# A change to a kernel

A Trainium2 kernel in raw Bass. Each change is traced through the code before it is run; then its result is given, and at the end why.

## The inputs

From the reference program:

~~~python
D_MODEL = 2048
BATCH = 1
SEQ = 256
DEPTH = 1
N_MEM = 256
D_MIX = 2 * D_MODEL
D_SSD = D_MIX // 2
D_SC = D_MIX - D_SSD
SSD_HEADDIM = 64
SSD_HEADS = D_SSD // SSD_HEADDIM
SSD_GROUPS = 4
SSD_STATE = 128
SSD_CONV = 4
SSD_CHUNK = 256
D_XBC = D_SSD + 2 * SSD_GROUPS * SSD_STATE
DT_MIN = 1e-3
DT_MAX = 1e-1
SC_CONV = 3
SC_GROUPS = 16
XA_HEADS = 4
XA_HEADDIM = 128
D_XA = XA_HEADS * XA_HEADDIM
D_FF = ((8 * D_MODEL + 3 * 256 - 1) // (3 * 256)) * 256
NORM_EPS = 1e-5
D_IN_PROJ = D_SSD + D_XBC + SSD_HEADS + 3 * D_SC
IN_SPLITS = [D_SSD,
             D_SSD + D_XBC,
             D_SSD + D_XBC + SSD_HEADS,
             D_SSD + D_XBC + SSD_HEADS + D_SC,
             D_SSD + D_XBC + SSD_HEADS + 2 * D_SC]
CHUNK = 64
Q_BLOCK = 128
HEAD_DIM = 64
N_HEADS_DIFF = D_MODEL // (4 * HEAD_DIM)
N_HEADS_SB = D_MODEL // (4 * HEAD_DIM)
N_HEADS_CH = D_MODEL // (4 * HEAD_DIM)
DIFF_WIDTH = N_HEADS_DIFF * 2 * HEAD_DIM
SB_WIDTH = N_HEADS_SB * HEAD_DIM
def setup_inputs(seed=0):
    out = dict(first_inputs(seed))
    for name, value in second_inputs(seed + 1).items():
        if name != "x":
            out[name + "_2"] = value
    return out
def setup_inputs(seed=0):
    import zlib
    import numpy as np
    out = dict(_drawn_inputs(seed))
    spreads = {}
    factors = {'d_skip': 6.176,
     'ssd_norm': 3.839,
     'sc_norm': 4.28,
     'mem_norm': 8.0,
     'norm_xa': 8.0,
     'norm_ffn': 4.111,
     'lambda_q2_2': 8.0,
     'lambda_k2_2': 7.822,
     'diff_subln_2': 2.747,
     'sb_norm_2': 2.841,
     'ch_norm_2': 2.889,
     'conv_b_2': 7.018,
     'lambda_q1_2': 64.0,
     'lambda_k1_2': 8.0,
     'ffn_norm_2': 3.43}
    for name, (base, spread) in spreads.items():
        noise = np.random.default_rng([zlib.crc32(name.encode()), seed]).standard_normal(out[name].shape)
        drawn = base * np.exp(spread * noise) if base else spread * noise
        out[name] = jnp.asarray(drawn.astype(out[name].dtype))
    for name, factor in factors.items():
        out[name] = (out[name] * factor).astype(out[name].dtype)
    return out
~~~

## The kernel

This version passes the check below. Parts that the changes do not touch are left out, as marked.

~~~python
from contextlib import ExitStack
import numpy as np
import concourse.bass as bass
from concourse import mybir
F32 = mybir.dt.float32
F32R = mybir.dt.float32r
ALU = mybir.AluOpType
ACT = mybir.ActivationFunctionType
AX = mybir.AxisListType.X
P = 128
T = 256
BLK = 128
# ... lines 13 to 16 left out
NEG = -1e30
LN = 5
LN_EXP = 6
PARTS = [(0, 16), (16, 32), (32, 44)]
VEC = [
    ("ssd_conv_w", 96), ("ssd_conv_b", 24), ("sc_conv_w", 48), ("sc_norm", 16),
    ("ssd_norm", 16), ("norm_xa", 16), ("mem_norm", 16), ("norm_ffn", 16), ("norm_final", 16),
    ("attn_norm_2", 16), ("diff_subln_2", 1), ("sb_norm_2", 4), ("ch_norm_2", 4), ("ffn_norm_2", 16),
# ... lines 25 to 31 stand in the diff
    for name, w in table:
        out[name] = (at, w)
        at += w
    return out, at
VOFF, NVEC = offsets(VEC)
C1OFF, NC1 = offsets(C1)
# ... lines 38 to 48 left out
LAST = ("d12", 3)
# ... lines 50 to 102 left out
MADE = {}
# ... lines 104 to 108 left out
def made(version, k):
    _, base, per = MADE[version]
# ... lines 111 to 146 left out
def leaving(lag):
    out = {}
    for n, (stage, j, *_) in enumerate(GEMM):
        out.setdefault(END[n] // 4 - 1 + lag(stage), []).append((stage, j))
    return out
TASKS = tasks()
TASKS_AT = {}
# ... lines 154 to 159 stand in the diff
    "mcol": [("b", 0, 2, "mcol_ok", 1, 1)],
    "rcol": [("b", 0, 2, "rcol_ok", 1, 1)],
    "sc": [("b", 9, 11, "sc_root", 1, 1)],
    "cb": [(f"b{g}", 6 + g, 8 + g, "cb_copy", 4, g + 1) for g in range(4)],
# ... lines 164 to 170 stand in the diff
    "dfb": [("o", 0, 5, "dif_y", 1, 1), ("n", 2, 4, "dif_root", 1, 1)],
    "stk": [("s0", 2, 4, "stk_q", 2, 1), ("s1", 2, 4, "stk_q", 2, 2), ("c0", 10, 12, "stk_z", 2, 1),
            ("c1", 10, 12, "stk_z", 2, 2), ("o", 16, 21, "stk_y", 1, 1), ("n", 18, 20, "stk_root", 1, 1)],
    "bnd": [("s0", 2, 4, "bnd_max", 2, 1), ("s1", 2, 4, "bnd_max", 2, 2), ("t0", 9, 11, "bnd_copy", 2, 1),
            ("t1", 9, 11, "bnd_copy", 2, 2), ("o", 12, 17, "bnd_y", 1, 1), ("n", 14, 16, "bnd_root", 1, 1)],
}
def bank_table():
    uses = []
    for at, kind, i in TASKS:
        for name, lo, hi, sem, per, nth in BANKS.get(kind, ()):
            if sem == "y_made":
# ... lines 182 to 187 stand in the diff
    for lo, hi, kind, i, name, sem, value in uses:
        free = [b for b in range(4) if until[b] < lo]
        assert free, (kind, i, name, lo)
        b = min(free, key=lambda x: until[x])
        out[kind, i, name] = (b, last[b])
        until[b], last[b] = hi, (sem, value)
    return out
BANK = bank_table()
class Seq:
    def __init__(self, e, sems, own):
        self.e, self.sems, self.own = e, sems, own
        self.count, self.had = {}, {}
        self.at = (own, 0)
    def wait_ge(self, name, n):
        if n > self.had.get(name, 0):
            self.e.wait_ge(self.sems[name], n)
            self.had[name] = n
    def then_inc(self, ins, name=None, n=None):
        name = name or self.own
        n = n or self.count.get(name, 0) + 1
        ins.then_inc(self.sems[name], 1)
        self.count[name] = n
        self.at = (name, n)
class Side:
    def __init__(self, programs):
        self.programs, self.live = programs, []
    def step(self, t):
        for kind, i in TASKS_AT.get(t, ()):
            if kind in self.programs:
                self.live.append(self.programs[kind](i))
        for g in list(self.live):
            if next(g, self) is self:
                self.live.remove(g)
def idle(n):
    for _ in range(n):
        yield
SEMS = (
    "pe_own act_own dve_own pool_own raw0 raw1 raw2 raw3 x0 x1 x2 x3 x4 x5 x6 x7 c1 raw_first whi_first wlo_first scaled vec mem c2 rel rows bias masked out "
# ... lines 226 to 232 stand in the diff
    "dif_s dif_max dif_exp dif_w dif_turn dif_copy dif_pv dif_sq dif_n dif_root dif_y "
    "stk_s stk_q stk_ln stk_m stk_c stk_z stk_exp stk_a stk_pv stk_sq stk_n stk_root stk_y "
    "bnd_s bnd_max bnd_exp bnd_w bnd_turn bnd_copy bnd_pv bnd_sq bnd_n bnd_root bnd_y gain_x xt_turn xt_copy fgain half last_x fin_gain fsq fin_mean fin_root fin_ok"
).split()
class Chip:
    def __init__(self, nc, ctx, d, out):
# ... lines 239 to 246 left out
        self.CR = sb("CR", [P, 640], F32R)
        self.SEL = sb("SEL", [P, 32], F32R)
# ... lines 249 to 257 left out
        self.c1 = AR[:, g + NVEC:g + NVEC + NC1]
        g += NVEC + NC1
        self.SM = SM = AR[:, g:g + 512]
# ... lines 261 to 264 left out
        self.R = [AR[:, 5120:5632], AR[:, 5632:6144]]
        self.RN, self.RSQ, self.RN2 = AR[:, 17096:17352], SM[:, 224:480], SM[:, 224:480]
        self.SUM, self.SQ = self.G[0], [self.G[1], self.G[2]]
        self.MSUM, self.MSQ, self.RMB = self.M[0], [self.M[1], self.M[2]], self.G[3][:, 0:T]
# ... lines 269 to 280 stand in the diff
        self.lam = SM[:, 0:16]
        self.inv, self.nlam, self.eps_a, self.gain_a = (self.lam[:, i:i + 1] for i in (7, 8, 9, 10))
        self.Q = {"a": AR[:, 0:2048], "b": AR[:, 6144:7168], "c": AR[:, 0:1024]}
        self.K = {"a": AR[:, 2048:4096], "b": AR[:, 7168:8192], "c": AR[:, 1024:2048]}
        self.V = {"a": AR[:, 4096:6144], "b": AR[:, 8192:9216], "c": AR[:, 2048:3072]}
        self.BIAS = AR[:, 3072:5120]
        self.XT, self.fgain, self.fst = AR[:, 0:4096], AR[:, 6144:8192], SM[:, 0:16]
        self.rows = nc.dram_tensor("rel_rows", [8, P, 384], F32).ap()
        self.bias = bass.AP(tensor=self.rows.tensor, offset=127, ap=[[383, P], [384 * P, 8], [1, 256]])
        G, M, N0, N1, R = self.G, self.M, self.N0, self.N1, self.R
        self.u = [G[3], G[4]]
        self.sc_v, self.sc_q = [M[0], M[1]], [M[2], M[3]]
        self.bc_q, self.xs_q = [M[0], M[1]], [M[2], M[3], M[4]]
        self.dt_t = [G[5], M[0], M[1]]
        self.ssd_e = [(G[3], G[4]), (G[5], M[0]), (M[1], M[2])]
# ... lines 296 to 310 left out
    def hi(self, op, k, n=1):
        return self.half(op, k, n, 0)
    def lo(self, op, k, n=1):
# ... lines 314 to 317 left out
    def const(self, name):
        o, w = C1OFF[name]
        return self.c1[:, o:o + w]
# ... lines 321 to 325 left out
    def bank(self, kind, i, name):
        return self.misc[BANK[kind, i, name][0]]
# ... lines 328 to 333 left out
def sync_program(e, c):
    s = Seq(e, c.sems, "pe_own")
    def load(w):
        name, i = ORDER[w // 2]
        if w >= NRAW:
            s.wait_ge("wlo", w - NRAW + 1)
        e.dma_start(c.raw[:, w % NRAW, :], c.d[name][i][:, (w % 2) * SUB:(w % 2 + 1) * SUB]).then_inc(c.sems[f"raw{w % NRAW}"], 16)
# ... lines 341 to 356 left out
    e.dma_start(c.c1, c.d["c1"]).then_inc(c.sems["c1"], 16)
# ... lines 358 to 365 left out
    s.wait_ge("bias", 16)
def tensor_program(e, c):
    p = Seq(e, c.sems, "pe_own")
    def mm(out, l, r, start, stop):
        return e.matmul(out, l, r, start=start, stop=stop)
# ... lines 371 to 375 left out
    def column(kind, i, row, ready, n, name):
        bank = take(kind, i, "b")
        p.wait_ge(ready, n)
        mm(bank[:, 0:1], row[:, 0:P], c.ident[:, 0:1], True, True)
        p.then_inc(mm(bank[:, 1:2], row[:, P:T], c.ident[:, 0:1], True, True), name)
    def norm(n):
        bank = take("norm", n, "b")
        if n == 0:
            p.wait_ge("c1", 16)
# ... lines 385 to 387 left out
    def mcol(_):
        column("mcol", 0, c.RMB, "mnorm_ok", 1, "mcol_turn")
        yield
    def rcol(_):
        column("rcol", 0, c.RN, "rr", 1, "rcol_turn")
        yield
    def mnorm(_):
        bank = take("mnorm", 0, "b")
# ... lines 396 to 398 left out
    def sc(j):
        yield from idle(9)
        bank = take("sc", j, "b")
        p.wait_ge("sc_sq", j + 1)
        p.then_inc(mm(bank, c.ones, c.sc_q[j % 2], True, True), "sc_sum")
        yield
    def cb(_):
        yield from idle(6)
        p.wait_ge("xbc_silu", 4)
        for g in range(4):
            bank = take("cb", 0, f"b{g}")
            mm(bank[:, 0:256], c.BM[:, g * T:g * T + 128], c.CM[:, g * T:(g + 1) * T], True, True)
            p.then_inc(mm(bank[:, 256:384], c.BM[:, g * T + 128:(g + 1) * T], c.CM[:, g * T + 128:(g + 1) * T], True, True),
                       "cb_mm")
            yield
    def dt(_):
        yield from idle(10)
        xv = c.dt_t[0][0:32, 0:T]
        bank = take("dt", 0, "t")
        p.wait_ge("dt_v", 3)
        e.transpose(bank[:, 0:32], xv[:, 0:P], c.ident[0:32, 0:32])
        p.then_inc(e.transpose(bank[:, 32:64], xv[:, P:T], c.ident[0:32, 0:32]), "dt_p")
        yield from idle(7)
        bank = take("dt", 0, "n")
        p.wait_ge("dt_v", 5)
# ... lines 424 to 429 left out
        for o in (0, 32):
            last = mm(row[o:o + 32, 128:256], c.adt[:, 32:64], c.tri[:, 0:128], False, True)
        p.then_inc(last, "dt_p")
        yield
    def xs(j):
        yield from idle(6)
        q = c.xs_q[j % 3]
        bank = take("xs", j, "b")
        p.wait_ge("xbc_silu", 4 + j + 1)
        for t in range(2):
            for i in range(2):
                last = e.transpose(bank[:, t * T + i * P:t * T + (i + 1) * P], q[:, i * T + t * P:i * T + (t + 1) * P], c.ident)
        p.then_inc(last, "xs_turn")
# ... lines 443 to 455 stand in the diff
            E = c.ssd_e[i % 3][n]
            o = bank[64 * n:64 * n + 64, 0:T]
            p.wait_ge("ssd_e", 2 * i + n + 1)
            mm(o, c.XS[:, 64 * h:64 * h + 64], E[:, 0:256], True, False)
            last = mm(o[:, 128:256], c.XS[:, 2048 + 64 * h:2048 + 64 * h + 64], E[:, 256:384], False, True)
        p.then_inc(last, "ssd_pv")
        yield
    def grp(g):
        yield from idle(7)
        bank = take("grp", g, "b")
        p.wait_ge("grp_add", g + 1)
        p.then_inc(mm(bank[:, 0:T], c.ones, c.grp_q[0][:, 0:T], True, True), "grp_sum")
        yield
    def xa(h):
        bank = take("xa", h, "s")
# ... lines 471 to 476 left out
        bank = take("xa", h, "t")
# ... lines 478 to 484 left out
        bank = take("xa", h, "o")
# ... lines 486 to 492 left out
    def dfa(h):
# ... lines 494 to 497 left out
        for n, bank in enumerate(banks):
            lo, hi = 64 * n, 64 * n + 64
            mm(bank[:, 0:128], Q[lo:hi, h * T:h * T + 128], K[lo:hi, h * T:h * T + 128], True, True)
        for n, bank in enumerate(banks):
            lo, hi = 64 * n, 64 * n + 64
            p.then_inc(mm(bank[:, 128:384], Q[lo:hi, h * T + 128:(h + 1) * T], K[lo:hi, h * T:(h + 1) * T], True, True),
# ... lines 504 to 506 left out
        bank = take("dfa", h, "t")
# ... lines 508 to 514 left out
        bank = take("dfb", h, "o")
# ... lines 516 to 520 left out
        bank = take("dfb", h, "n")
# ... lines 522 to 524 left out
    def stk(i):
# ... lines 526 to 528 left out
        for n in range(2):
            lo, hi = 64 * n, 64 * n + 64
# ... lines 531 to 533 left out
            p.then_inc(mm(bank[:, 256:384], K[lo:hi, i * T + 128:(i + 1) * T], Q[lo:hi, i * T + 128:(i + 1) * T], True, True),
# ... lines 535 to 545 left out
        bank = take("stk", i, "o")
# ... lines 547 to 555 left out
        bank = take("stk", i, "n")
# ... lines 557 to 559 left out
    def bnd(i):
# ... lines 561 to 565 left out
        for n, bank in enumerate(banks):
            lo, hi = 64 * n, 64 * n + 64
            mm(bank[:, 0:128], Q[lo:hi, i * T:i * T + 128], K[lo:hi, i * T:i * T + 128], True, True)
        for n, bank in enumerate(banks):
            lo, hi = 64 * n, 64 * n + 64
            p.then_inc(mm(bank[:, 128:384], Q[lo:hi, i * T + 128:(i + 1) * T], K[lo:hi, i * T:(i + 1) * T], True, True),
# ... lines 572 to 580 left out
        bank = take("bnd", i, "o")
# ... lines 582 to 590 left out
        bank = take("bnd", i, "n")
# ... lines 592 to 595 left out
        bank = take("xt", j, "b")
# ... lines 597 to 605 left out
    side = Side({"norm": norm, "mnorm": mnorm, "mcol": mcol, "rcol": rcol, "sc": sc, "cb": cb, "dt": dt, "xs": xs, "ssd": ssd,
# ... lines 607 to 656 left out
def scalar_program(e, c):
    a = Seq(e, c.sems, "act_own")
    table = [None]
    def load(which):
        if table[0] != which:
            table[0] = which
            e.add_instruction(mybir.InstLoadActFuncSet(name=e.bass.get_next_instruction_name(), ins=[], outs=[],
                                                       act_func_set_id=which))
# ... lines 665 to 667 left out
    def root(dst, src, scale, eps, name):
        load(LN_EXP)
        a.then_inc(e.activation(dst, src, ACT.Ln, bias=eps, scale=scale))
        a.wait_ge(*a.at)
        a.then_inc(e.activation(dst, dst, ACT.Exp, scale=-0.5), name)
# ... lines 673 to 689 left out
    def refine(r, m, mean, n, rooted):
        a.wait_ge(mean, n)
        load(LN_EXP)
        a.then_inc(e.activation(r, m, ACT.Ln, bias=0.0, scale=1.0))
        a.wait_ge(*a.at)
        a.then_inc(e.activation(r, r, ACT.Exp, scale=-0.5), rooted)
    def norm(n):
        _, r = norm_dst(c, n)
# ... lines 698 to 700 left out
    def msq(_):
        for i in range(8):
            a.wait_ge("mem", 16)
# ... lines 704 to 707 left out
    def mnorm(_):
# ... lines 709 to 711 left out
    def mem(_):
        a.wait_ge("sub_done", subs("wo2"))
        for k in range(16):
            a.wait_ge("mem", 16)
            a.then_inc(e.activation(c.hi("H", k), c.XS[:, k * T:(k + 1) * T], ACT.Copy, scale=c.col("mem_norm", k)), "h_hi")
            if k % 2:
                yield
    def sc(j):
        v, q = c.sc_v[j % 2], c.sc_q[j % 2]
        yield from idle(4)
        a.wait_ge("sc_v", j + 1)
        a.then_inc(e.activation(q, v, ACT.Square), "sc_sq")
        yield from idle(6)
        a.wait_ge("sc_sum", j + 1)
        root(q, c.bank("sc", j, "b"), 1.0 / 128, c.col("eps5"), "sc_root")
        yield from idle(3)
        a.wait_ge("sc_gain", j + 1)
        a.then_inc(e.activation(c.hi("Y", 2 * j, 2), two(v), ACT.Copy), "y_hi")
        yield
    def cb(_):
        yield from idle(7)
        for g in range(4):
            a.wait_ge("cb_mm", g + 1)
            a.then_inc(e.activation(c.CB[:, g * 384:(g + 1) * 384], c.bank("cb", 0, f"b{g}")[:, 0:384], ACT.Copy), "cb_copy")
            yield
    def dt(_):
        x, y, _m = c.dt_t
        xv, ab, e1, u1 = (q[0:32, :] for q in (x[:, 0:T], x[:, T:2 * T], y[:, 0:T], y[:, T:2 * T]))
        load(LN_EXP)
        o = VOFF["a_log"][0]
        a.then_inc(e.activation(c.arow, c.vec[:, o:o + 32], ACT.Exp))
        a.wait_ge("dt_v", 1)
        a.then_inc(e.activation(ab, xv, ACT.Abs))
        a.wait_ge(*a.at)
        a.then_inc(e.activation(e1, ab, ACT.Exp, scale=-1.0), "dt_a")
# ... lines 747 to 753 stand in the diff
        a.then_inc(e.activation(c.ACS[0:64, 256:384], row[:, 128:256], ACT.Copy), "acs_hi")
        yield
    def xs(j):
        yield from idle(7)
        a.wait_ge("xs_turn", j + 1)
        dst = c.XS.rearrange("p (t n) -> p t n", t=2)[:, :, j * T:(j + 1) * T]
        a.then_inc(e.activation(dst, c.bank("xs", j, "b").rearrange("p (t n) -> p t n", t=2), ACT.Copy), "xs_copy")
        yield
    def ssd(i):
        yield
        load(LN_EXP)
        a.wait_ge("xbc_conv", 12)
        for n, h in enumerate((2 * i, 2 * i + 1)):
            E, bank = c.ssd_e[i % 3][n], c.bank("ssd", i, f"b{n}")
            a.wait_ge("dt_v", 6)
            a.wait_ge("ssd_pv", i - 2) if i > 2 else None
            a.wait_ge("ssd_dec", 2 * i + n + 1)
            a.then_inc(e.activation(E[:, 0:256], bank[:, 0:256], ACT.Exp, bias=c.nacs[:, h:h + 1]))
            a.then_inc(e.activation(E[:, 256:384], bank[:, 256:384], ACT.Exp, bias=c.nacs[:, 32 + h:33 + h]), "ssd_exp")
        yield
    def grp(g):
        for n in range(2):
            a.wait_ge("ssd_z", 4 * g + 4)
            if g:
                a.wait_ge("grp_y", 2 * g)
            z = c.Z[:, (4 * g + 2 * n) * T:(4 * g + 2 * n + 2) * T]
            if n:
                a.then_inc(e.activation(c.grp_q[n], z, ACT.Square), "grp_sq")
# ... lines 782 to 784 left out
        a.wait_ge("grp_sum", g + 1)
        root(c.grp_q[0][:, 0:T], c.bank("grp", g, "b")[:, 0:T], 1.0 / 512, c.col("eps5"), "grp_root")
        yield from idle(3)
        for n in range(2):
            a.wait_ge("sub_done", subs("z"))
            a.wait_ge("grp_y", 2 * g + n + 1)
            a.then_inc(e.activation(c.hi("H", 4 * g + 2 * n, 2), two(c.Z[:, (4 * g + 2 * n) * T:(4 * g + 2 * n + 2) * T]), ACT.Copy), "h_hi")
            yield from idle(2)
    def xa(h):
# ... lines 794 to 796 left out
        bank = c.bank("xa", h, "s")
        a.wait_ge("xa_max", h + 1)
        a.then_inc(e.activation(Pb[:, 0:T], bank[:, 0:T], ACT.Exp, bias=st[:, 0:1], accum_out=st[:, 2:3]))
        a.then_inc(e.activation(Pb[:, T:2 * T], bank[:, T:2 * T], ACT.Exp, bias=st[:, 1:2], accum_out=st[:, 3:4]), "xa_exp")
# ... lines 801 to 805 left out
        a.then_inc(e.activation(c.hi("Y", h), c.bank("xa", h, "o")[:, 0:T], ACT.Copy), "y_hi")
        yield
    def const(_):
        g8 = c.rel[0:8, :]
        a.wait_ge("y_made", made("xo", 3))
        e.dma_start(c.c2, c.d["c2"]).then_inc(c.sems["c2"], 16)
        e.dma_start(g8[:, 127:319], c.d["rel"]).then_inc(c.sems["rel"], 16)
        yield from idle(13)
        load(LN_EXP)
        a.wait_ge("lam_v", 2)
        a.then_inc(e.activation(c.lam[:, 2:4], c.lam[:, 0:2], ACT.Exp), "lam_a")
        yield from idle(4)
        a.wait_ge("fill", 1)
        for h in range(8):
            e.dma_start(c.rows[h:h + 1], g8[h:h + 1, 0:384].unsqueeze(1).to_broadcast([1, P, 384])).then_inc(c.sems["rows"], 16)
            yield from idle(8)
# ... lines 822 to 827 left out
    def gained_square(src, q, sem):
        a.then_inc(e.activation(q, src, ACT.Square), sem)
    def dfa(h):
        st = c.SM[:, 16 + 16 * h:32 + 16 * h]
        yield from idle(4)
        for n in range(2):
# ... lines 834 to 836 left out
            for o, w, i in ((0, 128, 0), (128, 256, 1)):
                a.then_inc(e.activation(Pb[:, o:o + w], Pb[:, o:o + w], ACT.Exp, bias=st[:, 2 * n + i:2 * n + i + 1],
# ... lines 839 to 844 left out
    def dfb(h):
# ... lines 846 to 855 left out
        a.then_inc(e.activation(c.hi("Y", h), q[:, 0:T], ACT.Copy), "y_hi")
        if h == 7:
            a.wait_ge("dif_pv", 8)
            a.wait_ge("rows", 128)
            e.dma_start(c.BIAS.rearrange("p (h n) -> p h n", h=8), c.bias).then_inc(c.sems["bias"], 16)
        yield
    def stk(i):
# ... lines 863 to 865 left out
        for n in range(2):
            q = lanes[n][1][:, 0:384]
            a.wait_ge("stk_q", 2 * i + n + 1)
            a.then_inc(e.activation(q, q, ACT.Exp, scale=-1.0))
        a.wait_ge(*a.at)
        for n in range(2):
            q = lanes[n][1][:, 0:384]
            a.then_inc(e.activation(q, q, ACT.Ln, bias=1.0), "stk_ln")
        yield from idle(8)
        load(LN_EXP)
        for n in range(2):
            z = lanes[n][0][:, 0:384]
            a.wait_ge("stk_z", 2 * i + n + 1)
            a.then_inc(e.activation(z, z, ACT.Exp), "stk_exp")
# ... lines 880 to 888 left out
        a.then_inc(e.activation(c.hi("Y", 8 + i), q[:, 0:T], ACT.Copy), "y_hi")
        yield
    def bnd(i):
# ... lines 892 to 894 left out
        for n, Pb in enumerate((P0, P1)):
            st = c.SM[:, 96 + 16 * (2 * i + n):112 + 16 * (2 * i + n)]
            a.wait_ge("bnd_max", 2 * i + n + 1)
            for o, w, k in ((0, 128, 0), (128, 256, 1)):
                a.then_inc(e.activation(Pb[:, o:o + w], Pb[:, o:o + w], ACT.Exp, bias=st[:, k:k + 1], scale=-1.0,
# ... lines 900 to 912 left out
        a.then_inc(e.activation(c.hi("Y", 12 + i), q[:, 0:T], ACT.Copy), "y_hi")
# ... lines 914 to 947 left out
    def leave(stage, j):
        if stage in ("bc", "xs"):
            i = j if stage == "bc" else 4 + j
            q = c.bc_q[j % 2] if stage == "bc" else c.xs_q[j % 3]
            a.wait_ge("xbc_conv", i + 1)
            a.then_inc(silu(c.Z[:, j * 512:(j + 1) * 512] if stage == "bc" else q, q), "xbc_silu")
        elif stage == "z":
            z = c.Z[:, j * 512:(j + 1) * 512]
            a.wait_ge("z_made", j + 1)
            a.then_inc(silu(z, z), "z_silu")
# ... lines 958 to 973 left out
        elif stage[0] == "u":
# ... lines 975 to 977 left out
            a.then_inc(e.activation(c.hi("Y", 2 * (j - 8 * part), 2), two(q), ACT.Copy), "y_hi")
        elif stage in NEXT or stage in NORM:
            a.wait_ge(*done(stage, j))
            if stage in NEXT:
                version, gain = NEXT[stage]
                op = MADE[version][0]
                for k in (2 * j, 2 * j + 1):
                    a.then_inc(e.activation(c.hi(op, k), c.xt(k), ACT.Copy, scale=c.gain(gain, k)),
# ... lines 986 to 995 left out
        if stage == "wo1" and j == 7:
            a.wait_ge("ssd_z", 16)
            e.dma_start(c.XS, c.d["mem"]).then_inc(c.sems["mem"], 16)
    side = Side({"sqx": sqx, "norm": norm, "msq": msq, "mnorm": mnorm, "mem": mem, "sc": sc, "cb": cb, "dt": dt, "xs": xs,
                 "ssd": ssd, "grp": grp, "xa": xa, "const": const, "mid": mid, "dfa": dfa, "dfb": dfb, "stk": stk, "bnd": bnd, "xt": xt})
    def h0(k):
        a.wait_ge(f"x{k // 2}", 16)
        a.then_inc(e.activation(c.hi("H", k), c.xt(k), ACT.Copy, scale=c.mix[:, k:k + 1]), "h_hi")
# ... lines 1004 to 1042 left out
def vector_program(e, c):
# ... lines 1044 to 1049 left out
    def lo(op, k, n, src, gain=None):
        hi, name = c.hi(op, k, n).bitcast(F32), "h_hi" if op == "H" else "y_hi"
# ... lines 1052 to 1054 left out
        if gain is None:
            v.then_inc(e.tensor_tensor(c.lo(op, k, n), src, hi, ALU.subtract), made_)
        else:
            v.then_inc(e.scalar_tensor_tensor(c.lo(op, k, n), src, gain, hi, ALU.mult, ALU.subtract), made_)
# ... lines 1059 to 1063 left out
    def conv(dst, src, taps, bias, width, name=None):
        if bias is None:
            v.then_inc(e.tensor_scalar(dst[:, 0:T], src[:, 0:T], taps(width - 1), None, ALU.mult))
        else:
            v.then_inc(e.tensor_scalar(dst[:, 0:T], src[:, 0:T], taps(width - 1), bias, ALU.mult, ALU.add))
        for sh in range(1, width):
            v.wait_ge(*v.at)
            v.then_inc(e.scalar_tensor_tensor(dst[:, sh:T], src[:, 0:T - sh], taps(width - 1 - sh), dst[:, sh:T], ALU.mult, ALU.add),
                       name if sh == width - 1 else None)
    def mean2(m, bank, eps, name):
        v.then_inc(e.tensor_scalar(m, bank[:, 0:T], 1.0 / 2048, eps, ALU.mult, ALU.add))
        v.wait_ge(*v.at)
        v.then_inc(e.scalar_tensor_tensor(m, bank[:, T:2 * T], 1.0 / 2048, m, ALU.mult, ALU.add), name)
    def newton(r, m, u, rooted, n, name=None):
# ... lines 1078 to 1082 left out
        v.then_inc(e.scalar_tensor_tensor(r, u, 1.5, r, ALU.add, ALU.mult), name)
    def norm(n):
        eps, r = norm_dst(c, n)
        bank = c.bank("norm", n, "b")
# ... lines 1087 to 1092 left out
    def mnorm(_):
        bank = c.bank("mnorm", 0, "b")
# ... lines 1095 to 1099 left out
    def mem(_):
        for k in range(16):
            lo("H", k, 1, c.XS[:, k * T:(k + 1) * T], c.col("mem_norm", k))
            if k % 2:
                yield
    def sc(j):
        x, q = c.sc_v[j % 2], c.sc_q[j % 2]
        yield from idle(12)
        v.wait_ge("sc_root", j + 1)
        for i in range(2):
            v.then_inc(e.scalar_tensor_tensor(x[:, i * T:(i + 1) * T], x[:, i * T:(i + 1) * T], c.col("sc_norm", 2 * j + i),
                                              q[:, i * T:(i + 1) * T], ALU.mult, ALU.mult), "sc_gain" if i else None)
# ... lines 1112 to 1117 stand in the diff
        mk, rc = m[0:32, 0:T], m[0:32, T:2 * T]
        v.wait_ge(*v.at)
        v.then_inc(e.tensor_scalar(xv, xv, c.col("dt_bias")[0:32, :], None, ALU.add), "dt_v")
        v.wait_ge("dt_a", 1)
        v.then_inc(e.tensor_scalar(u1, e1, 1.0, None, ALU.add), "dt_v")
        yield from idle(2)
        v.wait_ge("dt_a", 2)
        v.then_inc(e.tensor_scalar(u1, u1, -1.0, None, ALU.add))
# ... lines 1126 to 1129 left out
        v.then_inc(e.tensor_tensor(u1, u1, mk, ALU.add))
        v.then_inc(e.tensor_tensor(ab, ab, mk, ALU.add))
# ... lines 1132 to 1135 left out
        v.then_inc(e.tensor_tensor(ab, ab, rc, ALU.mult))
        v.wait_ge(*v.at)
        v.then_inc(e.scalar_tensor_tensor(xv, xv, 0.0, ab, ALU.max, ALU.add), "dt_v")
        yield from idle(7)
# ... lines 1140 to 1145 stand in the diff
        yield from idle(7)
# ... lines 1147 to 1153 stand in the diff
        yield
    def ssd(i):
        yield from idle(2)
# ... lines 1157 to 1171 stand in the diff
        v.then_inc(e.tensor_tensor(z, c.bank("ssd", i, "o")[:, 0:T], z, ALU.mult), "ssd_z")
        yield
    def grp(g):
        r = c.grp_q[0][:, 0:T]
        yield from idle(10)
        for n in range(2):
            v.wait_ge("grp_root", g + 1)
            for i in range(2):
                k = 4 * g + 2 * n + i
                z = c.Z[:, k * T:(k + 1) * T]
                v.then_inc(e.scalar_tensor_tensor(z, z, c.col("ssd_norm", k), r, ALU.mult, ALU.mult), "grp_y" if i else None)
# ... lines 1183 to 1200 left out
    def const(_):
        lam, lv, q = c.lam, c.const2("lam"), c.lam_q
        v.then_inc(e.tensor_tensor(c.g12, c.vec[:, VOFF["norm_final"][0]:VOFF["norm_final"][0] + 16],
                                   c.vec[:, VOFF["attn_norm_2"][0]:VOFF["attn_norm_2"][0] + 16], ALU.mult))
        yield from idle(12)
        v.wait_ge("c2", 16)
        v.then_inc(e.tensor_copy(c.Dr, c.const2("dist")), "lam_v")
        yield
        for i in range(2):
            v.then_inc(e.tensor_tensor(q[:, 64 * i:64 * i + 64], lv[:, 128 * i:128 * i + 64], lv[:, 128 * i + 64:128 * i + 128], ALU.mult))
        v.wait_ge(*v.at)
        v.then_inc(e.tensor_reduce(lam[:, 0:2], q[:, 0:128].rearrange("p (a b) -> p a b", a=2), AX, ALU.add), "lam_v")
        yield from idle(3)
        v.wait_ge("lam_a", 1)
        v.then_inc(e.tensor_tensor(lam[:, 4:5], lam[:, 2:3], lam[:, 3:4], ALU.subtract))
        v.wait_ge(*v.at)
        v.then_inc(e.tensor_scalar(lam[:, 4:5], lam[:, 4:5], 0.8 - 0.6, None, ALU.add))
        v.wait_ge(*v.at)
        v.then_inc(e.tensor_scalar(lam[:, 5:6], lam[:, 4:5], -1.0, None, ALU.mult))
        v.wait_ge(*v.at)
        v.then_inc(e.tensor_tensor(lam[:, 6:7], lam[:, 4:5], lam[:, 5:6], ALU.max))
        v.wait_ge(*v.at)
        v.then_inc(e.tensor_scalar(lam[:, 6:7], lam[:, 6:7], 1.0, None, ALU.max))
        v.wait_ge(*v.at)
        v.then_inc(e.reciprocal(lam[:, 7:8], lam[:, 6:7]))
        v.wait_ge(*v.at)
        v.then_inc(e.tensor_tensor(lam[:, 8:9], lam[:, 5:6], lam[:, 7:8], ALU.mult))
        v.then_inc(e.tensor_tensor(lam[:, 9:10], lam[:, 7:8], lam[:, 7:8], ALU.mult))
        v.wait_ge(*v.at)
        v.then_inc(e.tensor_scalar(lam[:, 9:10], lam[:, 9:10], 1e-5, None, ALU.mult))
        v.then_inc(e.tensor_scalar(lam[:, 10:11], c.col("diff_subln_2"), 1.0 - (0.8 - 0.6), None, ALU.mult), "lam_v")
        yield
        g8 = c.rel[0:8, :]
        v.wait_ge("rel", 16)
        v.then_inc(e.tensor_copy(g8[:, 0:127], g8[:, 127:128].to_broadcast([8, 127])))
        v.then_inc(e.tensor_copy(g8[:, 319:384], g8[:, 318:319].to_broadcast([8, 65])), "fill")
        yield
# ... lines 1238 to 1248 left out
    def mcol(_):
        yield
        v.wait_ge("mcol_turn", 1)
        v.then_inc(e.tensor_copy(c.mcol, c.bank("mcol", 0, "b")[:, 0:2]), "mcol_ok")
        yield
    def rcol(_):
        yield
        v.wait_ge("rcol_turn", 1)
        v.then_inc(e.tensor_copy(c.ucol, c.bank("rcol", 0, "b")[:, 0:2]), "rcol_ok")
        yield
    def dfa(h):
# ... lines 1260 to 1284 left out
        for o, w, i in ((0, 128, 0), (128, 256, 1)):
            v.then_inc(e.scalar_tensor_tensor(P0[:, o:o + w], P0[:, o:o + w], st[:, 8 + i:9 + i], P1[:, o:o + w], ALU.mult, ALU.add),
# ... lines 1287 to 1296 left out
    def stk(i):
# ... lines 1298 to 1308 left out
        for n in range(2):
            z, q = lanes[n][0][:, 0:384], lanes[n][1][:, 0:384]
            v.wait_ge("stk_ln", 2 * i + n + 1)
            v.then_inc(e.scalar_tensor_tensor(q, z, 0.0, q, ALU.max, ALU.add))
# ... lines 1313 to 1315 left out
        for n in range(2):
            z = lanes[n][0][:, 0:384]
            v.wait_ge("stk_c", 2 * i + n + 1)
            v.then_inc(e.tensor_tensor(z, c.bank("stk", i, f"c{n}")[:, 0:384], z, ALU.add), "stk_z")
# ... lines 1320 to 1331 left out
    def bnd(i):
        P0, P1, q = c.bnd[i]
        yield from idle(2)
        if i == 0:
            v.wait_ge("bias", 16)
            ends = c.BIAS.rearrange("p (h n) -> p h n", h=8)[0:64, :, 192:256]
            v.then_inc(e.tensor_scalar(ends, ends, NEG, None, ALU.min), "masked")
        yield
        for n, Pb in enumerate((P0, P1)):
            st, bank = c.SM[:, 96 + 16 * (2 * i + n):112 + 16 * (2 * i + n)], c.bank("bnd", i, f"s{n}")
            bias = c.BIAS[:, (2 * i + n) * T:(2 * i + n + 1) * T]
# ... lines 1343 to 1348 left out
            for o, w, k in ((0, 128, 0), (128, 256, 1)):
                v.then_inc(e.tensor_tensor_reduce(Pb[:, o:o + w], bank[:, o:o + w], bias[:, 256 - w:256], -1.0, 3e38,
# ... lines 1351 to 1365 left out
    def gather(dst, stage, j):
# ... lines 1367 to 1369 left out
        v.then_inc(e.tensor_reduce(two(dst), c.acc[b].rearrange("p m (h t) -> p m t h", h=2), AX, ALU.add), f"acc{b}", turn + 1)
# ... lines 1371 to 1390 left out
    def leave(stage, j):
        if stage in VALUES or (stage, j) == LAST:
            return
        if stage in ("d10", "d11", "d12"):
# ... lines 1395 to 1399 left out
            v.then_inc(e.tensor_tensor(x, x, c.acc[b], ALU.add), f"acc{b}", turn + 1)
# ... lines 1401 to 1415 left out
        elif stage == "sb":
# ... lines 1417 to 1425 left out
            v.then_inc(e.tensor_tensor(x, u, x, ALU.mult), "sc_v")
        elif stage in ("bc", "xs"):
# ... lines 1428 to 1431 left out
            v.wait_ge("xbc_low", j + 5 if stage == "xs" else j + 1)
            v.wait_ge(*v.at)
            v.then_inc(e.tensor_tensor(two(u), c.acc[b][:, :, 0:T], two(u), ALU.add), f"acc{b}", turn + 1)
# ... lines 1435 to 1437 left out
            if stage == "bc":
                v.wait_ge("y_made", made("sc", 13 + 2 * j)) if j < 2 else None
                v.wait_ge("xbc_silu", j - 1) if j > 1 else None
            else:
                v.wait_ge("xs_turn", j - 2) if j > 2 else None
# ... lines 1443 to 1445 left out
        elif stage == "dt":
            b, turn = bank_of(stage, j)
            v.wait_ge("xbc_silu", 4)
            v.wait_ge("sub_done", subs(stage, j))
            x = c.dt_t[0][0:32, 0:T]
            v.then_inc(e.tensor_reduce(x, c.acc[b][0:32, 0, :].rearrange("p (h t) -> p t h", h=2), AX, ALU.add), f"acc{b}", turn + 1)
            v.wait_ge(*v.at)
            v.then_inc(e.tensor_tensor(x, x, c.RN[0:32, :], ALU.mult))
        elif stage == "z":
            z = c.Z[:, j * 512:(j + 1) * 512]
            v.wait_ge("cb_copy", 4)
            gather(z, stage, j)
            v.then_inc(times(z, z, c.RN), "z_made")
# ... lines 1459 to 1490 left out
        elif stage in RESIDUAL:
# ... lines 1492 to 1494 left out
            if stage not in NARROW:
                v.wait_ge(*v.at)
                v.then_inc(e.tensor_tensor(x, x, c.acc[b][:, :, T:2 * T], ALU.add))
            v.wait_ge(*v.at)
            v.then_inc(e.tensor_tensor(x, x, c.acc[b][:, :, 0:T], ALU.add), f"acc{b}", turn + 1)
    def follow(stage, j):
# ... lines 1501 to 1506 left out
        if stage in NEXT:
            version, gain = NEXT[stage]
            for k in (2 * j, 2 * j + 1):
                lo(MADE[version][0], k, 1, c.xt(k), c.gain(gain, k))
    def cr(_):
        v.wait_ge("c1", 16)
        for o in (0, 32):
# ... lines 1514 to 1523 stand in the diff
    lo0(0)
    half = SUB // 2
    v.wait_ge("whi_first", 1)
    v.then_inc(e.tensor_tensor(c.wlo[:, 0, 0:half], c.raw[:, 0, 0:half], c.whi[:, 0, 0:half].bitcast(F32), ALU.subtract), "wlo_first")
# ... lines 1528 to 1544 left out
    b, _ = bank_of(*LAST)
    for t in range(2):
# ... lines 1547 to 1553 left out
        v.then_inc(e.tensor_tensor(x3, x3, c.acc[b][:, t, :], ALU.add), "last_x")
        v.wait_ge("fsq", 7 + t)
        v.then_inc(e.tensor_reduce(m, c.fst[:, 4 * t:4 * t + 4], AX, ALU.add))
        v.wait_ge(*v.at)
        v.then_inc(e.tensor_scalar(m, m, 1.0 / 2048, c.col("eps6"), ALU.mult, ALU.add), "fin_mean")
# ... lines 1559 to 1562 left out
def gpsimd_program(e, c):
    g = Seq(e, c.sems, "pool_own")
    def add(n, i):
        g.wait_ge("sq", 8 * n + i + 1)
        g.wait_ge("sum_add", 7 * n + i - 1)
        g.then_inc(e.tensor_tensor(c.SUM, c.SUM, c.SQ[i % 2], ALU.add), "sum_add")
# ... lines 1569 to 1572 left out
    def msq(_):
        for i in range(1, 8):
# ... lines 1575 to 1577 left out
            g.then_inc(e.tensor_tensor(c.MSUM, c.MSUM, c.MSQ[i % 2], ALU.add), "madd")
# ... lines 1579 to 1583 left out
    def grp(k):
        q0, q1 = c.grp_q
        yield
        g.wait_ge("grp_sq", k + 1)
        g.then_inc(e.tensor_tensor(q0, q0, q1, ALU.add))
        g.wait_ge(*g.at)
        g.then_inc(e.tensor_tensor(q0[:, 0:T], q0[:, 0:T], q0[:, T:2 * T], ALU.add), "grp_add")
        yield
    side = Side({"sqx": sqx, "msq": msq, "mid": mid, "grp": grp})
# ... lines 1593 to 1598 left out
def build(nc, d, out):
    with ExitStack() as ctx:
        c = Chip(nc, ctx, d, out)
        with nc.Block() as blk:
            @blk.sync
            def _(e):
                sync_program(e, c)
            @blk.scalar
            def _(e):
                scalar_program(e, c)
            @blk.vector
            def _(e):
                vector_program(e, c)
            @blk.gpsimd
            def _(e):
                gpsimd_program(e, c)
            @blk.tensor
            def _(e):
# ... lines 1617 to 1639 left out
def layout(a):
# ... lines 1641 to 1644 left out
    su, sb_, sc = w[:, 5152:7200], w[:, 7200:9248], w[:, 9248:11296]
# ... lines 1646 to 1664 left out
    for name, (o, n) in VOFF.items():
        if name == "free":
            continue
        if name in ("a_log", "d_skip"):
            v = np.broadcast_to(a[name].reshape(1, 32), (P, 32))
        elif name == "dt_bias":
            v = np.concatenate([a[name].reshape(32), np.zeros(96, f)]).reshape(P, 1)
        elif name in ("eps5", "eps6"):
            v = np.full((P, 1), 1e-5 if name == "eps5" else 1e-6, f)
        else:
            v = columns(a[name])
        vec[:, o:o + n] = v
    d["vec"] = vec
# ... lines 1678 to 1684 stand in the diff
    d0 = np.where(ki[:, :P] // 64 <= qi // 64, -np.abs(qi - ki[:, :P]), NEG)
    d1 = np.where(ki // 64 <= (qi + P) // 64, -np.abs(qi + P - ki), NEG)
    lam = np.concatenate([a[n].reshape(1, 64) for n in ("lambda_q1_2", "lambda_k1_2", "lambda_q2_2", "lambda_k2_2")], axis=1)
    bd = (i[:, None] // 64 == i[None, :] // 64).astype(f)
    d["c2"] = np.concatenate([bd, le.T, -cm, cm, d0, d1, np.broadcast_to(lam, (P, 256))],
                             axis=1).astype(f)
    d["fgain"] = np.ascontiguousarray(np.broadcast_to(a["final_norm_2"].reshape(1, 2048), (P, 2048)))
    d["rel"] = np.ascontiguousarray(a["rel_bias_2"][0][:, ::-1])
# ... lines 1693 to 1708 left out
~~~

## The check

Each version is built for the chip and then run in the instruction-level simulator with its race detector on. The run must end, and the outputs must be finite and agree with the reference within bounds. A version can fail by a data race, a semaphore race, a deadlock, NaN or inf, wrong values, a read of memory that it has not written, or a refusal by the build. The simulator fills memory that was never written with NaN and refuses most reads of bytes that still belong to an earlier tile.

## Change 1, to the kernel above

~~~diff
--- before.py
+++ after.py
@@ -25,7 +25,7 @@
     ("conv_w_2", 132), ("conv_b_2", 44), ("free", 16), ("dt_bias", 1), ("a_log", 32),
     ("d_skip", 32), ("eps5", 1), ("eps6", 1),
 ]
-C1 = [("ident", 128), ("tri", 384), ("mneg", 128)]
+C1 = [("ident", 128), ("tri", 384), ("free", 128)]
 C2 = [("bd", 128), ("tri2", 128), ("nm", 384), ("cm", 384), ("dist", 384), ("lam", 256)]
 def offsets(table):
     out, at = {}, 0
@@ -154,6 +154,7 @@
 for _t, _kind, _i in TASKS:
     TASKS_AT.setdefault(_t, []).append((_kind, _i))
 XA_PV = (14, 13, 13, 11)
+SSD_PV = (10, 6)
 BANKS = {
     "norm": [("b", 0, 3, "norm_mean", 1, 1)],
     "mnorm": [("b", 0, 2, "mnorm_mean", 1, 1)],
@@ -164,7 +165,7 @@
     "dt": [("t", 10, 11, "dt_v", 6, 4), ("n", 17, 18, "dt_v", 6, 6)],
     "xs": [("b", 6, 8, "xs_copy", 1, 1)],
     "xt": [("b", 0, 2, "xt_copy", 1, 1)],
-    "ssd": [("b0", 0, 2, "ssd_exp", 2, 1), ("b1", 0, 2, "ssd_exp", 2, 2), ("o", 6, 9, "ssd_z", 1, 1)],
+    "ssd": [("b0", 0, 2, "ssd_exp", 2, 1), ("b1", 0, 2, "ssd_exp", 2, 2), ("o", 0, 3, "ssd_z", 1, 1)],
     "grp": [("b", 7, 9, "grp_root", 1, 1)],
     "xa": [("s", 0, 2, "xa_exp", 1, 1), ("t", 6, 8, "xa_copy", 1, 1), ("o", 0, 1, "y_made", 0, 0)],
     "dfa": [("s0", 2, 4, "dif_max", 2, 1), ("s1", 2, 4, "dif_max", 2, 2), ("t", 8, 9, "dif_copy", 1, 1)],
@@ -182,6 +183,8 @@
                 lo, hi, value = XA_PV[i], XA_PV[i] + 2, made("xo", i)
             else:
                 value = per * i + nth
+            if sem == "ssd_z":
+                lo, hi = lo + SSD_PV[i % 2], hi + SSD_PV[i % 2]
             uses.append((at + lo, at + hi, kind, i, name, sem, value))
     uses.sort(key=lambda u: u[0])
     until, last, out = [-1] * 4, [None] * 4, {}
@@ -226,7 +229,7 @@
     "whi wlo sub_done acc0 acc1 h_hi h_made y_hi y_made cr "
     "sq sum_add norm_sum norm_mean norm_root norm_ok "
     "msq madd mnorm_sum mnorm_mean mnorm_root mnorm_ok mcol_turn mcol_ok rcol_turn rcol_ok "
-    "sc_conv sc_sq sc_sum sc_root sc_gain sc_v xbc_low xbc_conv xbc_silu cb_mm cb_copy dt_v dt_a dt_p acs_hi xs_turn xs_copy z_made z_silu "
+    "sc_conv sc_sq sc_sum sc_root sc_gain sc_v xbc_low xbc_conv xbc_silu cb_mm cb_copy cb_mask dt_v dt_a dt_p dt_pos dt_log acs_hi xs_turn xs_copy z_made z_silu "
     "ssd_dec ssd_exp ssd_e ssd_pv ssd_z grp_sq grp_add grp_sum grp_root grp_y "
     "xa_s xa_max xa_exp xa_w xa_turn xa_copy xa_pv xqk qk ffn_gate ffn_up ffn_conv ffn_silu "
     "lam_v lam_a fill rr mid_x "
@@ -269,12 +272,13 @@
         self.ident, self.tri = self.const("ident"), self.const("tri")
         self.ones = self.tri[:, 128:256]
         CR = self.CR
-        self.ACS, self.MNr, self.Ir = CR[:, 0:384], CR[:, 384:512], CR[:, 512:640]
+        self.ACS = CR[:, 0:384]
         self.Dr, self.dist = CR[:, 0:384], CR[:, 0:384].bitcast(F32)
         self.Z, self.XS, self.CB = AR[:, 0:4096], AR[:, 4096:8192], AR[:, 8192:9728]
         self.BM, self.CM = self.Z[:, 0:1024], self.Z[:, 1024:2048]
         self.dtT, self.nacs, self.arow, self.adt = SM[:, 0:64], SM[:, 64:128], SM[:, 128:160], SM[:, 160:224]
         self.KT, self.VM, self.QT = self.Z[:, 0:1024], self.Z[:, 1024:2048], self.Z[:, 2048:3072]
+        self.ldt = SM[:, 224:288]
         self.mcol, self.xstat = SM[:, 200:202], SM[:, 160:192]
         self.g12, self.ucol = SM[:, 480:496], SM[:, 496:498]
         self.c2 = AR[:, 9216:9216 + NC2]
@@ -443,13 +447,11 @@
         yield
     def ssd(i):
         p.wait_ge("dt_v", 6)
-        p.wait_ge("cr", 6)
+        p.wait_ge("cr", 4)
         for n, h in enumerate((2 * i, 2 * i + 1)):
             bank = take("ssd", i, f"b{n}")
-            mm(bank[:, 0:384], c.SEL[:, h:h + 1].to_broadcast([P, P]), c.ACS, True, False)
-            ends = bank.rearrange("p (a b) -> p a b", a=2)[:, :, 0:128]
-            p.then_inc(mm(ends, c.Ir, c.MNr.unsqueeze(1).to_broadcast([P, 2, P]), False, True), "ssd_dec")
-        yield from idle(6)
+            p.then_inc(mm(bank[:, 0:384], c.SEL[:, h:h + 1].to_broadcast([P, P]), c.ACS, True, True), "ssd_dec")
+        yield from idle(SSD_PV[i % 2])
         bank = take("ssd", i, "o")
         p.wait_ge("xs_copy", i // 2 + 1)
         for n, h in enumerate((2 * i, 2 * i + 1)):
@@ -747,7 +749,11 @@
         load(LN)
         a.wait_ge("dt_v", 2)
         a.then_inc(e.activation(ab, u1, ACT.Ln), "dt_a")
-        yield from idle(17)
+        yield from idle(13)
+        a.wait_ge("dt_pos", 1)
+        load(LN)
+        a.then_inc(e.activation(c.ldt, c.ldt, ACT.Ln), "dt_log")
+        yield from idle(4)
         row = c.bank("dt", 0, "n")[0:64, 128:384]
         a.wait_ge("dt_p", 2)
         a.then_inc(e.activation(c.ACS[0:64, 0:256], row, ACT.Copy))
@@ -1112,6 +1118,13 @@
         yield from idle(2)
         lo("Y", 2 * j, 2, x)
         yield
+    def cb(_):
+        yield from idle(8)
+        for g in range(4):
+            own = c.CB[:, g * 384:(g + 1) * 384].rearrange("p (a b) -> p a b", a=3)[:, 0:3:2, :]
+            v.wait_ge("cb_copy", g + 1)
+            v.then_inc(e.tensor_tensor(own, own, c.tri[:, 0:P].unsqueeze(1).to_broadcast([P, 2, P]), ALU.mult), "cb_mask")
+            yield
     def dt(_):
         x, y, m = c.dt_t
         xv, ab, e1, u1 = (q[0:32, :] for q in (x[:, 0:T], x[:, T:2 * T], y[:, 0:T], y[:, T:2 * T]))
@@ -1140,6 +1153,7 @@
         v.wait_ge("dt_p", 1)
         v.then_inc(e.tensor_copy(c.dtT, c.bank("dt", 0, "t")[:, 0:64]), "dt_v")
         v.wait_ge(*v.at)
+        v.then_inc(e.tensor_scalar(c.ldt, c.dtT, 1e-38, None, ALU.max), "dt_pos")
         for t in range(2):
             v.then_inc(e.scalar_tensor_tensor(c.adt[:, t * 32:(t + 1) * 32], c.dtT[:, t * 32:(t + 1) * 32], -1.0, c.arow,
                                               ALU.mult, ALU.mult), "dt_v" if t else None)
@@ -1147,7 +1161,8 @@
         v.wait_ge("dt_p", 2)
         bank = c.bank("dt", 0, "n")
         v.wait_ge("acs_hi", 1)
-        v.then_inc(e.tensor_scalar(c.nacs, bank[:, 0:64], -1.0, None, ALU.mult))
+        v.wait_ge("dt_log", 1)
+        v.then_inc(e.scalar_tensor_tensor(c.nacs, bank[:, 0:64], -1.0, c.ldt, ALU.mult, ALU.add))
         low = c.ACS[32:64, :]
         v.then_inc(e.tensor_tensor(low[:, 0:256], bank[32:64, 128:384], low[:, 0:256].bitcast(F32), ALU.subtract))
         v.then_inc(e.tensor_tensor(low[:, 256:384], bank[32:64, 256:384], low[:, 256:384].bitcast(F32), ALU.subtract), "dt_v")
@@ -1157,15 +1172,15 @@
         for n, h in enumerate((2 * i, 2 * i + 1)):
             E, g = c.ssd_e[i % 3][n], h // 8
             cb = c.CB[:, g * 384:(g + 1) * 384]
-            v.wait_ge("cb_copy", g + 1)
+            v.wait_ge("cb_mask", g + 1)
             v.wait_ge("ssd_exp", 2 * i + n + 1)
-            v.then_inc(e.scalar_tensor_tensor(E[:, 0:256], cb[:, 0:256], c.dtT[:, h:h + 1], E[:, 0:256], ALU.mult, ALU.mult))
-            v.then_inc(e.scalar_tensor_tensor(E[:, 256:384], cb[:, 256:384], c.dtT[:, 32 + h:33 + h], E[:, 256:384], ALU.mult, ALU.mult))
+            v.then_inc(e.scalar_tensor_tensor(E[:, 0:256], E[:, 0:256], c.dtT[:, h:h + 1], cb[:, 0:256], ALU.min, ALU.mult))
+            v.then_inc(e.scalar_tensor_tensor(E[:, 256:384], E[:, 256:384], c.dtT[:, 32 + h:33 + h], cb[:, 256:384], ALU.min, ALU.mult))
             v.wait_ge(*v.at)
             diag = two(E)[:, :, 0:P]
             v.then_inc(e.scalar_tensor_tensor(diag, c.ident.unsqueeze(1).to_broadcast([P, 2, P]), c.col("d_skip", h), diag,
                                               ALU.mult, ALU.add), "ssd_e")
-        yield from idle(6)
+        yield from idle(SSD_PV[i % 2])
         z = c.Z[:, i * T:(i + 1) * T]
         v.wait_ge("ssd_pv", i + 1)
         v.wait_ge("z_silu", i // 2 + 1)
@@ -1514,10 +1529,8 @@
             v.then_inc(e.tensor_copy(c.SEL[o:o + 32, :], c.ident[o:o + 32, o:o + 32]), "cr")
         v.then_inc(e.tensor_copy(c.SEL[64:P, :], c.ident[64:P, 0:32]), "cr")
         v.then_inc(e.tensor_scalar(c.ACS[64:P, :], c.const("tri")[64:P, :], 0.0, None, ALU.mult), "cr")
-        v.then_inc(e.tensor_copy(c.MNr, c.const("mneg")), "cr")
-        v.then_inc(e.tensor_copy(c.Ir, c.ident), "cr")
-        yield
-    side = Side({"norm": norm, "mnorm": mnorm, "mcol": mcol, "rcol": rcol, "mem": mem, "sc": sc, "dt": dt, "ssd": ssd, "grp": grp,
+        yield
+    side = Side({"norm": norm, "mnorm": mnorm, "mcol": mcol, "rcol": rcol, "mem": mem, "sc": sc, "cb": cb, "dt": dt, "ssd": ssd, "grp": grp,
                  "xa": xa, "const": const, "cr": cr, "qa": qa, "mid": mid, "dfa": dfa, "dfb": dfb, "stk": stk, "bnd": bnd})
     def lo0(k):
         lo("H", k, 1, c.xt(k), c.mix[:, k:k + 1])
@@ -1678,7 +1691,7 @@
     i = np.arange(P)
     le = (i[:, None] <= i[None, :]).astype(f)
     one = np.ones((P, P), f)
-    d["c1"] = np.concatenate([np.eye(P, dtype=f), le, one, one, np.where(le > 0, 0, NEG).astype(f)], axis=1)
+    d["c1"] = np.concatenate([np.eye(P, dtype=f), le, one, one, 0 * one], axis=1)
     lt = (i[:, None] < i[None, :]).astype(f)
     cm = np.concatenate([lt, one, lt], axis=1)
     qi, ki = i[:, None], np.arange(T)[None, :]
~~~

### Trace

1. Hunks, in order.
- `C1`: "mneg" becomes "free", same 128 columns.
- `SSD_PV = (10, 6)`; `BANKS["ssd"]` "o" span becomes (0, 3), shifted in `bank_table` by `SSD_PV[i % 2]`.
- `SEMS`: adds `cb_mask`, `dt_pos`, `dt_log`.
- `Chip`: drops `MNr`, `Ir`; adds `ldt = SM[:, 224:288]`.
- PE `ssd`: waits `cr` 4, one matmul per head, delay `SSD_PV[i % 2]`.
- ACT `dt`: Ln of `ldt`; idle 17 split 13 + 4.
- DVE: new `cb`; `dt` writes `ldt` and a new `nacs`; `ssd` uses min, waits `cb_mask`, new delay.
- DVE `cr`: two copies removed; `Side` gains `cb`.
- `layout`: last block of `c1` is zeros.

2. Constants. The array is eye, le, one, one, zeros: 5 × 128 = 640 columns; `C1` is 128 + 384 + 128 = 640. `c.tri[:, 0:P]` is `le`, 1 where row ≤ column. Printed users of `mneg`, `MNr`, `Ir` are all removed.

3. Semaphore `cr`. The loop over o = 0, 32 gives 2, `SEL[64:P]` the third, the `ACS[64:P]` zeroing the fourth. The removed copies were 5 and 6. `p.wait_ge("cr", 4)` equals the new total. No other printed wait names `cr`.

4. Decay matmul. It writes `bank[:, 0:384]` with start and stop both True. ACT reads 0:256 and 256:384, so every byte read was written. `start` clears the bank's bits and overwrites, so stale PSUM does not enter. `ssd_dec` still rises once per head, to 2i + n + 1.

5. Mask. `CB` in group g is laid out as columns 0:128 (source rows 0..127, outputs 0..127), 128:256 (outputs 128..255), 256:384 (second diagonal block). `[:, 0:3:2, :]` picks blocks 0 and 2, the two diagonal blocks. Partition is the source and column the output, so `le` keeps source ≤ output. The middle block needs no mask. Shapes agree: [128, 2, 128] against a broadcast tri. All operands are in SBUF from partition 0, hence one quadrant.

6. Order of the mask. ACT copies at task steps 7, 8, 9, 10; DVE masks at 8, 9, 10, 11 behind `cb_copy` g + 1. DVE `ssd` waits `cb_mask` g + 1 with g = h // 8: ssd 0 needs 1, ssd 7 (heads 14, 15) needs 2, ssd 15 needs 4. Could DVE wait on its own later increment? `dt` runs from `xbc_silu` 4, the same gate PE `cb` has, and its last piece is some 17 steps on; ssd needs `dt_v` 6. The task start lines are left out, but this dependency places the masks well before. `c1` was waited for in `cr` on DVE. The `z` gather waits `cb_copy` 4 to overwrite `BM` and `CM`; the mask touches neither.

7. `ldt` handshake. DVE writes `dtT` (`dt_v` 4), waits on `v.at`, writes `ldt` with `dt_pos` 1. The following `adt` reads `dtT`, already waited for. ACT waits `dt_pos` 1, takes Ln in place, increments `dt_log`. DVE waits `dt_log` 1 before `nacs`. Each edge has its wait. `dt_v` still ends at 6: 1 bias, 2 u1, 3 softplus, 4 copy, 5 adt, 6 low part. Bank releases at `dt_v` 4 and 6 keep their meaning.

8. Does the ACT wait close a cycle? PE transposes at dt step 10 behind `dt_v` 3; DVE copies after it; ACT sits at step 13; PE's cumulative sums and DVE's last piece are at about 17. The `dt_pos` wait needs only work of step 10 or so. ACT reaches 13 + 4 = 17 for `acs_hi`, as before. No cycle.

9. Bytes of `ldt`. `dtT` 0:64, `nacs` 64:128, `arow` 128:160, `adt` 160:224, so `ldt` at 224:288 touches none of them, nor `g12` at 480. It overlaps `RSQ` and `RN2` (224:480). The later normalisation starts after SSD output, and `mean2` comes behind `nacs` on DVE. `RSQ` readers are in left-out lines. The name and the `sb` product suggest the short convolution, which precedes `bc`, and `bc` waits for its `y_made`; that is an inference, so some risk stays here.

10. Activation tables. `load(LN)` precedes the Ln. `ssd` and `root` call `load(LN_EXP)` before Exp. The Copy activations between are in every set according to the Trainium skill (ScalarE: Activation LUTs). No printed Exp follows under the wrong table.

11. Arithmetic. `nacs` = -acs_j + ln dt_j, one PSUM and one SBUF input, legal on DVE. ACT gives exp(acs_i - acs_j + ln dt_j). For i ≥ j, acs falls with i, so the value is at most dt_j apart from rounding; min with `dtT[:, h]` changes nothing material. The product with CB is the old result. Second block uses `32 + h` in both `nacs` and `dtT`. The floor 1e-38 prevents ln 0; it alters only a negligible dt.

12. Masked half, i < j. The exponent can now be positive, up to about a sum of 127 terms dt·A. With `DT_MAX` 0.1 and a decay of several units it may pass 88, so Exp may return inf in `E`. Then min(inf, dt) = dt, and dt × 0 = 0, so no NaN forms: min comes before the multiply, and `d_skip` is added only through `ident`. The `E` that reaches PE is finite. An intermediate inf in the ACT output remains possible, which would matter if the simulator rejects infinities on the way; the outputs are not affected.

13. PV delay. Do `ssd_pv` counts stay in i order? Even i runs at its start + 10, odd i at start + 6. With a spacing of 4 both fall on one step, and `self.live` keeps even first; a spacing under 4 would swap them. The spacing lies in left-out lines. PE and DVE use the same delay, so DVE's last piece stays two steps behind PE's. Odd i, last of each group of four, keeps its old step, so `grp` waiting for `ssd_z` 4g + 4 sees no later finish.

14. E reuse at spacing 4. ACT ssd 3 at step 13 waits `ssd_pv` 1, made at step 10. Ssd 5 at 21 waits 3, made at 18. Ssd 15 at 61 waits 13 (PV of i = 12), made at 58. No cycle, and the wait keeps `ssd_e[i % 3]` safe.

15. Banks at spacing 4, pair starting at 0: "o" spans 10..13 twice, decays 8..10 and 12..14. At steps 10, 12 and 13 all four banks are used, never five. A `grp` bank fits only in the gaps, such as steps 14 to 17 modulo 8. Releases come from `last[b]`: the PV banks use `ssd_z` i + 1, in order. The exact table depends on left-out task times; an assertion failure cannot be shown.

16. Weighing. Counts, masks, handshakes and algebra close. The riskiest new access is the unmasked Exp, closed for the outputs by `ALU.min` with `dtT` ahead of the zero in `CB`. Remaining doubts, by weight: an infinity seen on the way, the bank table and PV order, and the `RSQ` overlap. None is shown by printed lines. The forecast is a pass.

Verdict before the run: it passes the check (chance of passing: 68 in 100).

### Result

The version produced NaN or inf.

~~~text
NonfiniteError: dt.float32@PS_set+3072:[[4096, 128], [1, 256]]_acted has 23 nonfinite elements, 0.0701904296875%
~~~

## Trying a fix

Step 12 found this: 23 is the message's count of infinities among the 128 × 256 results of the Exp over `bank[:, 0:256]`, 0.0702 percent, from a PSUM bank at offset 3072. They arise on the unmasked side i < j; `ALU.min` comes too late. A repair must bound the exponent before `ACT.Exp`.

~~~diff
--- before.py
+++ after.py
@@ -166,5 +166,5 @@
     "xs": [("b", 6, 8, "xs_copy", 1, 1)],
     "xt": [("b", 0, 2, "xt_copy", 1, 1)],
-    "ssd": [("b0", 0, 2, "ssd_exp", 2, 1), ("b1", 0, 2, "ssd_exp", 2, 2), ("o", 0, 3, "ssd_z", 1, 1)],
+    "ssd": [("b0", 0, 2, "ssd_cap", 2, 1), ("b1", 0, 2, "ssd_cap", 2, 2), ("o", 0, 3, "ssd_z", 1, 1)],
     "grp": [("b", 7, 9, "grp_root", 1, 1)],
     "xa": [("s", 0, 2, "xa_exp", 1, 1), ("t", 6, 8, "xa_copy", 1, 1), ("o", 0, 1, "y_made", 0, 0)],
@@ -231,5 +231,5 @@
     "msq madd mnorm_sum mnorm_mean mnorm_root mnorm_ok mcol_turn mcol_ok rcol_turn rcol_ok "
     "sc_conv sc_sq sc_sum sc_root sc_gain sc_v xbc_low xbc_conv xbc_silu cb_mm cb_copy cb_mask dt_v dt_a dt_p dt_pos dt_log acs_hi xs_turn xs_copy z_made z_silu "
-    "ssd_dec ssd_exp ssd_e ssd_pv ssd_z grp_sq grp_add grp_sum grp_root grp_y "
+    "ssd_dec ssd_cap ssd_exp ssd_e ssd_pv ssd_z grp_sq grp_add grp_sum grp_root grp_y "
     "xa_s xa_max xa_exp xa_w xa_turn xa_copy xa_pv xqk qk ffn_gate ffn_up ffn_conv ffn_silu "
     "lam_v lam_a fill rr mid_x "
@@ -767,14 +767,13 @@
         yield
     def ssd(i):
-        yield
+        yield from idle(3)
         load(LN_EXP)
         a.wait_ge("xbc_conv", 12)
         for n, h in enumerate((2 * i, 2 * i + 1)):
-            E, bank = c.ssd_e[i % 3][n], c.bank("ssd", i, f"b{n}")
+            E = c.ssd_e[i % 3][n]
             a.wait_ge("dt_v", 6)
             a.wait_ge("ssd_pv", i - 2) if i > 2 else None
-            a.wait_ge("ssd_dec", 2 * i + n + 1)
-            a.then_inc(e.activation(E[:, 0:256], bank[:, 0:256], ACT.Exp, bias=c.nacs[:, h:h + 1]))
-            a.then_inc(e.activation(E[:, 256:384], bank[:, 256:384], ACT.Exp, bias=c.nacs[:, 32 + h:33 + h]), "ssd_exp")
+            a.wait_ge("ssd_cap", 2 * i + n + 1)
+            a.then_inc(e.activation(E[:, 0:384], E[:, 0:384], ACT.Exp), "ssd_exp")
         yield
     def grp(g):
@@ -1171,4 +1170,14 @@
         yield from idle(2)
         for n, h in enumerate((2 * i, 2 * i + 1)):
+            E, bank = c.ssd_e[i % 3][n], c.bank("ssd", i, f"b{n}")
+            v.wait_ge("dt_v", 6)
+            v.wait_ge("xbc_conv", 12)
+            v.wait_ge("xs_turn", 7) if i == 2 else None
+            v.wait_ge("ssd_pv", i - 2) if i > 2 else None
+            v.wait_ge("ssd_dec", 2 * i + n + 1)
+            v.then_inc(e.tensor_scalar(E[:, 0:256], bank[:, 0:256], c.nacs[:, h:h + 1], 60.0, ALU.add, ALU.min))
+            v.then_inc(e.tensor_scalar(E[:, 256:384], bank[:, 256:384], c.nacs[:, 32 + h:33 + h], 60.0, ALU.add, ALU.min), "ssd_cap")
+        yield from idle(2)
+        for n, h in enumerate((2 * i, 2 * i + 1)):
             E, g = c.ssd_e[i % 3][n], h // 8
             cb = c.CB[:, g * 384:(g + 1) * 384]
@@ -1181,5 +1190,5 @@
             v.then_inc(e.scalar_tensor_tensor(diag, c.ident.unsqueeze(1).to_broadcast([P, 2, P]), c.col("d_skip", h), diag,
                                               ALU.mult, ALU.add), "ssd_e")
-        yield from idle(SSD_PV[i % 2])
+        yield from idle(SSD_PV[i % 2] - 2)
         z = c.Z[:, i * T:(i + 1) * T]
         v.wait_ge("ssd_pv", i + 1)
~~~

Exp now sees at most 60, so its result stays finite; kept entries have exponents near ln dt and are unchanged. DVE caps at step 2, ACT takes Exp at 3, DVE multiplies at 4, before PV at 6 or 10. The PSUM bank is released by `ssd_cap`, one step before its earliest reuse. New risks are left-out task spacing, tile ordering after the switch of writer, and the `RSQ` overlap that the first failure may hide. A pass is more likely than not. Chance of passing: 77 in 100.

The patched version passed the check.

The run confirms that capping the exponent at 60.0 before Exp cures the fault; the patched version was not run on a chip. Kept entries do not all have exponents near ln dt: apart from rounding they lie at or below it, and far below it where the decay is large. All of them are under 60.0, so the cap leaves them unchanged. The log dt bias and the mask in `CB` stay. It gives up Exp reading PSUM directly, at two more VectorE instructions per head. The waits that ScalarE's `ssd` keeps on `dt_v` and `ssd_pv` repeat VectorE's, and no run tested the `xs_turn` wait alone.

## Why change 1 failed

The check lists NaN or inf as a failure, and the message shows that this covers more than the outputs: it names an intermediate result. A finite product later does not redeem an infinite Exp.

Before the change, the second matmul added `NEG` to both diagonal blocks ahead of Exp, so the masked half gave 0 whatever its decay.

By the code's arithmetic a chip's outputs would not be harmed: min(inf, dt_j) is dt_j, and the zero in `CB` makes it 0. Not run.

The trace in hindsight. Step 12 reached the cause and said that it would matter if the simulator rejects infinities on the way. Step 16 ranked "an infinity seen on the way" as a doubt and forecast a pass, although the check lists NaN or inf as a failure and does not confine it to the outputs.

Step 12 gave the size only loosely. With 127 steps, a mean decay dt·|A| of about 0.7 makes their sum pass 88, before ln dt is added. At `DT_MAX` 0.1 that needs a magnitude of A near 7. The printed `scalar_tensor_tensor(xv, xv, 0.0, ab, ALU.max, ALU.add)` is a softplus, which `DT_MAX` does not cap.

Step 9's overlap doubt was not the reported fault: the patched version keeps `ldt` at `SM[:, 224:288]`, inside `RSQ`. Step 13's and step 15's doubts concern the delayed PV, whose `SSD_PV` steps the patched version also keeps.

To carry over. When a causal mask moves from before an Exp to after it, check how large the exponent in the masked half can become, and bound it before the Exp if nothing else keeps it under about 88. Past that the Exp result is infinite, which is itself a failure under a check that rejects infinities on the way, even when a later min and a zero remove it.
